# A change to a kernel

A Trainium2 kernel in raw Bass. Each change is traced through the code before it is run; then its result is given, and at the end why.

## The inputs

From the reference program:

~~~python
D_MODEL = 1024
BATCH = 1
SEQ = 512
DEPTH = 2
N_MIXERS = 2
N_RET_LAYERS = (DEPTH + N_MIXERS - 1) // N_MIXERS
N_S5_LAYERS = DEPTH // N_MIXERS
N_MOD = 9
D_FF = 2816
RET_HEADS = 4
RET_QK_DIM = D_MODEL // RET_HEADS
RET_V_DIM = 2 * D_MODEL // RET_HEADS
RET_CHUNK = 128
ROPE_THETA = 10000.0
S5_GROUP = 16
S5_GROUPS = D_MODEL // S5_GROUP
S5_STATE = 64
DT_MIN = 0.001
DT_MAX = 0.1
NORM_EPS = 1e-6
GN_EPS = 1e-5
kernel_name = "hybrid_retention_s5_macaron_adaln"
_drawn_inputs = setup_inputs
def setup_inputs(seed: int = 0) -> dict:
    key = jax.random.key(seed)
    ks = jax.random.split(key, 20)
    D, f32 = D_MODEL, jnp.float32
    G, P, K = S5_GROUPS, S5_STATE, S5_GROUP
    nrm = lambda k, shape, s: jax.random.normal(k, shape, f32) * s
    x = nrm(ks[0], (BATCH, SEQ, D), 1.0)
    c = nrm(ks[1], (BATCH, D), 1.0)
    positions = jnp.broadcast_to(jnp.arange(SEQ, dtype=jnp.int32), (BATCH, SEQ))
    ada_w = nrm(ks[2], (DEPTH, D, N_MOD * D), 0.5 * D ** -0.5)
    ada_b = nrm(ks[3], (DEPTH, N_MOD * D), 0.01)
    norm_g = 1.0 + nrm(ks[4], (DEPTH, 3, D), 0.02)
    ffn_w_in = nrm(ks[5], (DEPTH, 2, D, 2 * D_FF), D ** -0.5)
    ffn_w_out = nrm(ks[6], (DEPTH, 2, D_FF, D), D_FF ** -0.5)
    ret_in_w = 2 * RET_HEADS * RET_QK_DIM + 2 * RET_HEADS * RET_V_DIM
    ret_w_in = nrm(ks[7], (N_RET_LAYERS, D, ret_in_w), D ** -0.5)
    ret_w_out = nrm(ks[8], (N_RET_LAYERS, RET_HEADS * RET_V_DIM, D), (RET_HEADS * RET_V_DIM) ** -0.5)
    s5_a_re = -0.5 + nrm(ks[9], (N_S5_LAYERS, G, P), 0.01)
    s5_a_im = jnp.broadcast_to(math.pi * jnp.arange(P, dtype=f32), (N_S5_LAYERS, G, P))
    s5_b_re = nrm(ks[10], (N_S5_LAYERS, G, P, K), (2 * K) ** -0.5)
    s5_b_im = nrm(ks[11], (N_S5_LAYERS, G, P, K), (2 * K) ** -0.5)
    s5_c_re = nrm(ks[12], (N_S5_LAYERS, G, K, P), (2 * P) ** -0.5)
    s5_c_im = nrm(ks[13], (N_S5_LAYERS, G, K, P), (2 * P) ** -0.5)
    s5_d = nrm(ks[14], (N_S5_LAYERS, D), 1.0)
    s5_log_dt = jax.random.uniform(ks[15], (N_S5_LAYERS, G), f32,
                                   math.log(DT_MIN), math.log(DT_MAX))
    s5_w_glu = nrm(ks[16], (N_S5_LAYERS, D, 2 * D), D ** -0.5)
    final_g = 1.0 + nrm(ks[17], (D,), 0.02)
    return {"x": x, "c": c, "positions": positions,
            "ada_w": ada_w, "ada_b": ada_b, "norm_g": norm_g,
            "ffn_w_in": ffn_w_in, "ffn_w_out": ffn_w_out,
            "ret_w_in": ret_w_in, "ret_w_out": ret_w_out,
            "s5_a_re": s5_a_re, "s5_a_im": s5_a_im,
            "s5_b_re": s5_b_re, "s5_b_im": s5_b_im,
            "s5_c_re": s5_c_re, "s5_c_im": s5_c_im,
            "s5_d": s5_d, "s5_log_dt": s5_log_dt, "s5_w_glu": s5_w_glu,
            "final_g": final_g}
def setup_inputs(seed=0):
    import zlib
    import numpy as np
    out = dict(_drawn_inputs(seed))
    spreads = {}
    factors = {'ada_b': 4.287,
     'norm_g': 5.491,
     's5_a_re': 64.0,
     's5_a_im': 63.312,
     's5_b_re': 64.0,
     's5_b_im': 64.0,
     's5_c_re': 64.0,
     's5_c_im': 64.0,
     's5_log_dt': 64.0,
     'final_g': 8.185}
    for name, (base, spread) in spreads.items():
        noise = np.random.default_rng([zlib.crc32(name.encode()), seed]).standard_normal(out[name].shape)
        drawn = base * np.exp(spread * noise) if base else spread * noise
        out[name] = __import__('jax').numpy.asarray(drawn.astype(out[name].dtype))
    for name, factor in factors.items():
        out[name] = (out[name] * factor).astype(out[name].dtype)
    return out
~~~

## The kernel

This version passes the check below. Parts that the changes do not touch are left out, as marked.

~~~python
from contextlib import ExitStack, contextmanager
import numpy as np
import concourse.bass as bass
from concourse import mybir
F32 = mybir.dt.float32
F32R = mybir.dt.float32r
I32 = mybir.dt.int32
ALU = mybir.AluOpType
ACT = mybir.ActivationFunctionType
P = 128
D = 1024
L = 512
KT = D // P
TT = L // P
FF = 2816
FT = FF // P
N_MOD = 9
HEADS = 4
DV = 2 * D // HEADS
CW = 256
NORM_EPS = 1e-6
GN_EPS = 1e-5
FFN_PAIRS = FT // 2
# ... lines 24 to 26 left out
C_FFN = [0, 66, 100, 142]
C_RET = 34
C_RET_OUT = C_RET + 6 * HEADS
C_GLU = 134
N_CHUNKS = 176
ADA_W = 512
# ... lines 33 to 39 stand in the diff
GB = P // SK
REC = 4 * D
R_WIN, R_MT, R_YS, R_CT, R_ST = 0, D, 2 * D, 3 * D, 3 * D + D // 2
# ... lines 43 to 47 left out
COL_G = 2 * N_MOD * KT
COL_FG = COL_G + 6 * KT
COL_D = COL_FG + KT
# ... lines 51 to 53 left out
        self.eng, self.sem, self.n, self.i, self.per = eng, sem, 0, None, 0
# ... lines 55 to 60 left out
    def wait(self):
        self.eng.wait_ge(self.sem, self.value())
# ... lines 63 to 71 left out
def build(nc, ins, out):
    pos_d = ins["positions"]
    ctx = ExitStack()
    with ctx:
        def sem(name):
            return ctx.enter_context(nc.semaphore(name))
# ... lines 78 to 80 left out
        def sb(name, shape, dt=F32, at=None):
            size = 4 * int(np.prod(shape[1:]))
            if at is None:
                at = place["end"]
                place["end"] = (at + size + 31) // 32 * 32
                assert place["end"] <= nc.sbuf_usable_end, (name, place["end"])
            return nc.alloc_sbuf_tensor_at(name, shape, dt, offset=at)
        HB = 4 * KT * L
        h_at = place["end"]
# ... lines 90 to 96 left out
        s_buf = sb("s_buf", [P, 2, L])
# ... lines 98 to 100 left out
        ident = sb("ident", [P, P])
        ones = sb("ones", [P, 1])
        ones_d = sb("ones_d", [P, 1])
        mods = sb("mods", [P, 2 * N_MOD * KT])
        par = sb("par", [P, 3 * N_MOD * KT])
        csil = sb("csil", [P, KT])
        scale1 = sb("scale1", [P, KT])
        coef = sb("coef", [P, KT])
        ms = sb("ms", [P, TT])
        rstd = sb("rstd", [P, TT])
        mhalf = sb("mhalf", [P, TT])
# ... lines 112 to 115 left out
        sgn, cmask = s5_const[:, 0:1], s5_const[:, 1:1 + NC]
        rho = sb("rho", [P, G])
        g_at = place["end"]
# ... lines 119 to 125 stand in the diff
        pz_at = place["end"]
        pw1, pw2 = sb("pw1", [P, G, SC + 1]), sb("pw2", [P, G, SC + 1])
        pwx1, pwx2 = sb("pwx1", [P, G, SC]), sb("pwx2", [P, G, SC])
# ... lines 129 to 139 left out
        win_out = sb("win_out", [P, D], F32, g_at + 18 * 4 * L)
        lag_out = sb("lag_out", [SK, GB, P], F32, g_at + 20 * 4 * L)
# ... lines 142 to 144 left out
        tb = [sb("tb0", [P, REC], F32, h_at), sb("tb1", [P, REC], F32, h_at + HB)]
        tb += [sb(f"tb{2 + k}", [P, REC], F32, g_at + k * HB) for k in range(4)]
        tables = [*tb, tb[2], tb[3]]
        u = sb("u", [P, KT, L], F32, g_at + 4 * HB)
# ... lines 149 to 152 left out
        x_sb = sb("x_sb", [P, KT, L])
# ... lines 154 to 163 left out
        q_hi, q_lo = g_hi[:, RT + TT:RT + TT + 2, :], g_lo[:, RT + TT:RT + TT + 2, :]
        slots = [s_buf[:, 0], s_buf[:, 1], sq[:, 0], sq[:, 1]]
        gy = [s_buf[:, 0], s_buf[:, 1]]
        y_in = [sq[:, 0], sq[:, 1]]
        x_spill = nc.dram_tensor("x_spill", [P, KT, L], F32, kind="Internal").ap()
        rec = nc.dram_tensor("s5_rec", [KT, P, REC], F32, kind="Internal").ap()
        u_dram = nc.dram_tensor("u_dram", [KT, SC, P, NC], F32, kind="Internal").ap()
        y_dram = nc.dram_tensor("y_dram", [KT, SC, P, NC], F32, kind="Internal").ap()
        ps = ctx.enter_context(nc.psum_tensor("ps", [P, 8, L], F32))
# ... lines 173 to 179 left out
        ada_used, ada_acc_done, ada_summed, mods_done = (
            sem("ada_used"), sem("ada_acc_done"), sem("ada_summed"), sem("mods_done"))
        x_half, tile_done, value_half, stat_part = sem("x_half"), sem("tile_done"), sem("value_half"), sem("stat_part")
        x_done, sq_done, acc_done, stat_done = sem("x_done"), sem("sq_done"), sem("acc_done"), sem("stat_done")
        ms_done, rstd_done, rbc_done = sem("ms_done"), sem("rstd_done"), sem("rbc_done")
        xn_done, hf_done, h_hi_done, h_lo_done = sem("xn_done"), sem("hf_done"), sem("h_hi_done"), sem("h_lo_done")
        silu_done, prod_done, g_hi_done, g_lo_done = (
# ... lines 187 to 192 stand in the diff
        silu_g_done = sem("silu_g_done")
        v_hi_done, v_lo_done = sem("v_hi_done"), sem("v_lo_done")
        score_done, masked, s_hi_done, s_lo_done = sem("score_done"), sem("masked"), sem("s_hi_done"), sem("s_lo_done")
# ... lines 196 to 223 left out
        def _(sp):
# ... lines 225 to 232 left out
            def ffn(f):
                n0 = C_FFN[f]
                a_in, a_out = ADA_AT[f]
                def q_of(Q):
                    return (0, Q + ADA_FIRST) if f == 0 else (1, Q - 14)
                def in_pair(i, n, first, ada):
                    if not first:
                        load(n, 0, ffn_in[f][:, :, bass.ds(i * CW, CW)])
# ... lines 241 to 248 stand in the diff
                        if i == 0:
                            sp.wait_ge(h_lo_done, (HK[NORM_OF[f]] + 1) * KT)
# ... lines 251 to 257 left out
                                sp.wait_ge(c_used, i - 1)
                            sp.dma_start(c_raw[:], ins["s5_c"][i - 1]).then_inc(c_in, 16)
# ... lines 260 to 266 stand in the diff
                with sp.Fori(0, 2) as j:
                    n, k = j * 6 + (n0 + 2 * FFN_PAIRS), 0
                    for dp in range(2):
# ... lines 270 to 272 left out
                        if a_out is not None:
                            Q = j * 2 + (a_out + dp)
                            load_ada(Q, *q_of(Q))
            def retention():
                def head_chunk(h, k):
                    at = (h * CW, h * CW + D, h * DV + 2 * D, h * DV + (2 * D + CW),
                          h * DV + 4 * D, h * DV + (4 * D + CW))[k]
# ... lines 280 to 284 left out
                def head(h):
                    head_chunk(h, 2)
                    head_chunk(h, 3)
                    sp.wait_ge(masked, h * TT + 1)
                    sp.dma_start(decay[:], ins["decay"][bass.ds(h, 1), :, :].rearrange("a p n -> (a p) n")
                                 ).then_inc(decay_in, 16)
                    sp.dma_start(rec[bass.ds(h * 2, 2), :, R_MT:R_MT + D], ins["s5_zero"]).then_inc(rec_zeroed, 16)
# ... lines 292 to 296 left out
                sp.dma_start(x_spill, x_sb[:]).then_inc(spill_done, 16)
# ... lines 298 to 309 left out
                sp.dma_start(x_sb[:], x_spill).then_inc(back_done, 16)
# ... lines 311 to 335 left out
            sp.dma_start(par[:], ins["par"]).then_inc(par_in, 16)
            for pr in range(2):
                sp.dma_start(x_sb[:, 2 * pr:2 * pr + 2], ins["x_t"][:, 2 * pr:2 * pr + 2]).then_inc(x_in[pr], 16)
# ... lines 339 to 346 left out
            retention()
            ffn(1)
# ... lines 349 to 358 stand in the diff
            nc.gpsimd.memset(ones[:], 1.0).then_inc(consts, 1)
            nc.gpsimd.memset(mhalf[:], -0.5).then_inc(consts, 1)
            nc.gpsimd.memset(ones_d[:], 1.0 / D).then_inc(consts, 1)
            nc.gpsimd.memset(rho[:], float(np.e)).then_inc(consts_e, 1)
            pool.wait_ge(consts, 4)
            nc.gpsimd.affine_select(out=ident[:], in_=ident[:], compare_op=ALU.not_equal, fill=1.0, base=0,
                                    pattern=[[-1, P]], channel_multiplier=1).then_inc(consts, 1)
            def norm(k):
                pool.wait_ge(ms_done, k + 1)
                nc.gpsimd.tensor_tensor(rstd[:], ms[:], mhalf[:], ALU.pow).then_inc(rstd_done, 1)
            def retention():
                with pool.Fori(0, HEADS) as h:
                    for I in range(TT):
                        pool.wait_ge(gn_var, h * TT + (I + 1))
                        nc.gpsimd.tensor_tensor(gn[:, I % 2, 1:2], gn[:, I % 2, 0:1], mhalf[:, 0:1],
                                                ALU.pow).then_inc(gn_rstd, 1)
            def s5():
                pool.wait_ge(params_in, 32)
                pool.wait_ge(mods_done, MODS_NEED[5])
# ... lines 378 to 380 left out
                for b in range(KT):
# ... lines 382 to 384 left out
                    nc.gpsimd.tensor_tensor(decays[:].rearrange("p (g c) -> p g c", c=NC),
                                            rho[:, gs].unsqueeze(2).broadcast_to([P, GB, NC]),
                                            cmask.unsqueeze(1).broadcast_to([P, GB, NC]),
                                            ALU.mult).then_inc(decays_done, 1)
# ... lines 389 to 398 left out
            norm(5)
            norm(6)
        @block.scalar
        def _(act):
            st = Steps(act, act_steps)
            copy = lambda o, i: nc.scalar.activation(o, i, ACT.Copy)
            def split_hi(n, k, r=8):
                act.wait_ge(w_landed[k % 2], landed(n, k))
                act.wait_ge(w_used, n)
                copy(w_hi[k % 2][:, 0:HALF, :], w_raw[k % 2][:, 0:HALF, :]).then_inc(w_hi_half, 1)
                copy(w_hi[k % 2][:, HALF:r, :], w_raw[k % 2][:, HALF:r, :]).then_inc(w_hi_done, 1)
            def norm(k, shift, plain=None):
                for t in range(KT):
                    act.wait_ge(xn_done, 1 + KT * k + t + 1)
                    if plain is None:
                        nc.scalar.activation(h_hi[:, t], slots[t % 4], ACT.Identity,
                                             bias=mods[:, shift + t:shift + t + 1]).then_inc(h_hi_done, 1)
                    elif plain == "u":
                        nc.scalar.activation(u[:, t].rearrange("p (j c) -> p c j", j=SC),
                                             slots[t % 4].rearrange("p (c j) -> p c j", j=SC), ACT.Identity,
                                             bias=mods[:, shift + t:shift + t + 1],
                                             scale=scale1[:, t:t + 1]).then_inc(hf_done, 1)
                        if t:
# ... lines 422 to 433 stand in the diff
                              u[:, t].rearrange("p (j c) -> p j c", j=SC)).then_inc(u_out[t], 16)
            def us_load(t):
# ... lines 436 to 443 left out
            def first_tables(j):
                if j == 0:
                    act.wait_ge(tabs_out, 64)
                    act.wait_ge(win_stored, 16 * KT)
                    act.wait_ge(lag_stored, 16 * KT * SC)
                    act.wait_ge(ys_stored, 16 * KT)
                    for b in range(2):
                        act.dma_start(tables[b][:], rec[b]).then_inc(tb_in[b], 16)
            def square(pair, tile):
                act.wait_ge(x_half, pair + 2)
                act.wait_ge(acc_done, pair + 1)
# ... lines 455 to 479 stand in the diff
                    n = i * 2 + n0
                    if not begun:
                        split_hi(n + 1, 1)
                    act.wait_ge(w_used, n + 2)
                    act.wait_ge(g_lo_done, i + (FFN_PAIRS * f + 1))
                    nc.scalar.activation(s_buf[:], ps[:, 0:2], ACT.Silu).then_inc(silu_done, 1)
                    if b is not None:
                        win_copy(b)
                    split_hi(n + 2, 0)
                    act.wait_ge(prod_done, i + (FFN_PAIRS * f + 2))
                    copy(g_hi[:, bass.ds(i * 2, 2), :], s_buf[:]).then_inc(g_hi_done, 1)
                    if b is not None:
                        lag_copy(b)
                        lag_store(b)
                if f == 2:
                    for i in range(ADA_IN):
# ... lines 496 to 498 left out
                        in_pair(i, i - 1 if 0 < i <= KT else None)
                elif f == 0:
                    for i in range(WAVE_AT + 1):
                        in_pair(i, begun=i == 0)
# ... lines 503 to 505 left out
                    nc.scalar.activation(small["tn"], small["x"], ACT.Tanh, scale=0.5).then_inc(wave_done, 1)
# ... lines 507 to 512 left out
                out_phase(n0 + 2 * FFN_PAIRS, FFN_OUT, OUT_PAIRS * (SUB[f] + 1), last,
                          then=(None, tables_store, first_tables, None)[f])
            def win_copy(b):
# ... lines 516 to 518 left out
                copy(win_out[:], ps[:, 4:6].rearrange("p a n -> p (a n)")).then_inc(win_copied, 1)
                act.wait_ge(win_copied, b + 1)
                act.dma_start(rec[b, :, R_WIN:R_WIN + D], win_out[:]).then_inc(win_stored, 16)
            def lag_copy(b):
# ... lines 523 to 528 left out
                copy(lag_out[:], ps[0:SK, 6:8].rearrange("p a (g n) -> p (a g) n", n=P)).then_inc(lag_copied, 1)
# ... lines 530 to 536 left out
            def retention():
# ... lines 538 to 541 left out
                with act.Fori(0, HEADS) as h:
                    n = h * 6 + C_RET
                    split_hi(n + 2, 2)
                    for k in range(2):
                        act.wait_ge(rot_done, h * 2 + (k + 1))
                        copy((q_hi, k_hi)[k][:, 0:2, :], s_buf[:]).then_inc(rot_hi_done, 1)
# ... lines 548 to 562 left out
                    act.wait_ge(s_lo_done, h * TT + TT)
                    act.wait_ge(o_turned, h * TT + (TT + 1))
# ... lines 565 to 568 left out
                    for pr in range(2):
                        act.wait_ge(gated, h * 2 + (pr + 1))
                        copy(g_hi[:, bass.ds(h * TT + 2 * pr, 2), :], o_t[:, 2 * pr:2 * pr + 2, :]).then_inc(a_hi_done, 1)
# ... lines 572 to 576 left out
            def turned_output(h, I):
                act.wait_ge(o_turned, h * TT + (I + 2))
                copy(o_t[:, :, I * P:(I + 1) * P], ps[:, 3].rearrange("p (t n) -> p t n", t=TT)).then_inc(o_t_done, 1)
            def scores_hi(h, I):
                act.wait_ge(masked, h * TT + (I + 2))
                W = (I + 1) * P
                copy(s_hi[:, 0:W], s_buf[:, 1, 0:W]).then_inc(s_hi_done, 1)
            def s5():
# ... lines 585 to 588 left out
                def y_hi(b):
                    act.wait_ge(yt_in[b % 2], 16 * (b // 2 + 1))
                    copy(h_hi[:, b], y_in[b % 2]).then_inc(a5_hi, 1)
# ... lines 592 to 604 left out
                for dp in range(OUT_PAIRS):
# ... lines 606 to 610 left out
                    A(s_buf[:], ps[:, GLU_GATE[dp % 2]], ACT.Sigmoid).then_inc(gate_done, 1)
# ... lines 612 to 618 left out
            for pr in range(2, OUT_PAIRS):
                act.dma_start(x_sb[:, 2 * pr:2 * pr + 2], ins["x_t"][:, 2 * pr:2 * pr + 2]).then_inc(x_in[pr], 16)
# ... lines 621 to 625 left out
            nc.scalar.activation(csil[:], par[:, COL_C:COL_C + KT], ACT.Silu).then_inc(csil_done, 1)
            for pr in range(OUT_PAIRS):
                act.wait_ge(x_in[pr], 16)
                nc.scalar.activation(squares[:, 2 * pr:2 * pr + 2], x_sb[:, 2 * pr:2 * pr + 2],
                                     ACT.Square).then_inc(sq_done, 1)
            for k in range(2):
                act.wait_ge(w_landed[k], 16)
                copy(w_hi[k][:], w_raw[k][:]).then_inc(w_hi_done, 1)
            for t in range(KT):
                act.wait_ge(mods_ready, t + 1)
                act.wait_ge(xn_done, 1 + t + 1)
                nc.scalar.activation(h_hi[:, t], slots[t % 4], ACT.Identity, bias=mods[:, t:t + 1]).then_inc(h_hi_done, 1)
            ffn(0)
            norm(1, 3 * KT)
            retention()
            out_phase(C_RET_OUT, RET_OUT, OUT_PAIRS * 2, begun=True)
            norm(2, 6 * KT)
            ffn(1)
            act.wait_ge(tabs_out, 64)
            norm(3, 9 * KT)
            ffn(2)
            split_hi(C_GLU + 1, 1)
            norm(4, 12 * KT, "u")
# ... lines 649 to 655 stand in the diff
            V = nc.vector
            def split_lo(n, k, r=8):
                dve.wait_ge(w_hi_half, n + 2)
# ... lines 659 to 663 left out
            def ada_terms(raw, c0, into, first):
                for t in range(raw.shape[1]):
                    c = csil[:, c0 + t:c0 + t + 1]
                    if first and t == 0:
                        st(V.tensor_scalar(into, raw[:, t], c, None, ALU.mult))
                    else:
                        st.wait()
                        st(V.scalar_tensor_tensor(out=into, in0=raw[:, t], scalar=c, in1=into,
                                                  op0=ALU.mult, op1=ALU.add))
# ... lines 673 to 680 left out
            def ada_bias(Q):
                dve.wait_ge(ada_summed, Q + (ADA_FIRST + 1))
                at = bass.ds(Q * 4 + 4 * ADA_FIRST, 4)
                V.tensor_tensor(mods[:, at], ps[:, 6, 0:4], par[:, at], ALU.add).then_inc(mods_done, 1)
            def add_square(pair, t):
                dve.wait_ge(sq_done, 2 * pair + t - 3)
                st.wait()
                st(V.tensor_tensor(acc[:], acc[:], sq[:, t], ALU.add))
            def sum_done():
# ... lines 690 to 706 stand in the diff
                dve.wait_ge(rbc_done, k + 1)
                shift = (l * N_MOD + 3 * s) * KT
                st.wait()
                for t in range(KT):
                    if t >= 2:
                        if kind == "h":
                            norm_lo(k, t - 2, shift)
# ... lines 714 to 723 stand in the diff
                        V.tensor_tensor(slots[t % 4], x_sb[:, t], ps[:, 5], ALU.mult).then_inc(xn_done, 1)
# ... lines 725 to 730 stand in the diff
            def norm_lo(k, t, shift):
                dve.wait_ge(h_hi_done, HK[k] * KT + t + 1)
                V.scalar_tensor_tensor(out=h_lo[:, t], in0=slots[t % 4], scalar=mods[:, shift + t:shift + t + 1],
                                       in1=raw_f32(h_hi[:, t]), op0=ALU.add, op1=ALU.subtract).then_inc(h_lo_done, 1)
            def begin():
                st(V.memset(acc[:], 0.0))
                for pr in range(OUT_PAIRS):
                    dve.wait_ge(sq_done, pr + 1)
                    for t in range(2):
                        st.wait()
                        st(V.tensor_tensor(acc[:], acc[:], squares[:, 2 * pr + t], ALU.add))
# ... lines 742 to 774 left out
                dve.wait_ge(stat_done, 1)
                V.tensor_scalar(ms[:], ps[:, 4, 0:TT], 1.0 / D, NORM_EPS, ALU.mult, ALU.add).then_inc(ms_done, 1)
# ... lines 777 to 791 left out
                dve.sem_inc(mods_done, ADA_FIRST)
            def set_coef(l, s, factor, need):
                dve.wait_ge(mods_done, need)
# ... lines 795 to 802 left out
            def out_phase(n0, chunks, pair0, last=False, ada=None, begun=False, slot=None):
                m = len(chunks)
                def body(j, last, begun=False):
                    n = j * (2 * m) + n0
                    for dp in range(2):
                        for c in range(m):
                            k = dp * m + c
                            if not (last and k == 2 * m - 1) and not (begun and k == 0):
                                split_lo(n + (k + 1), k + 1, chunks[(c + 1) % m])
                            if ada is not None and c == 1:
                                ada_step(j * 2 + (ada + dp))
                            if slot is not None:
                                slot(j, dp * m + c)
                        pair = j * 2 + (pair0 + dp)
                        dve.wait_ge(tile_done, pair - TILES_LESS[pair0 // OUT_PAIRS])
                        residual(j, dp, 0)
                        add_square(pair, 0)
                        dve.wait_ge(w_used, n + (k + 2))
                        residual(j, dp, 1)
                        if ada is not None:
                            ada_bias(j * 2 + (ada + dp))
                        if (j, dp) != (1, 1):
                            add_square(pair, 1)
                        sum_done()
                body(0, False, begun)
                body(1, last)
            def ffn(f, last=False):
                n0 = C_FFN[f]
                a_in, a_out = ADA_AT[f]
                def in_pair(i, ada, early=None, parts=(None, None, None), begun=False):
                    n = i * 2 + n0
                    if not begun:
                        split_lo(n + 1, 1)
                    if ada:
                        ada_step(i + a_in)
                    if early:
                        early(i - 1)
                    if parts[0]:
                        parts[0]()
                    split_lo(n + 2, 0)
                    if parts[1]:
                        parts[1]()
                    dve.wait_ge(w_used, n + 3)
                    dve.wait_ge(silu_done, i + (FFN_PAIRS * f + 2))
                    V.tensor_tensor(s_buf[:], s_buf[:], ps[:, 2:4], ALU.mult).then_inc(prod_done, 1)
                    if ada:
                        ada_bias(i + a_in)
                    dve.wait_ge(g_hi_done, i + (FFN_PAIRS * f + 1))
                    V.tensor_tensor(g_lo[:, bass.ds(i * 2, 2), :], s_buf[:], raw_f32(g_hi[:, bass.ds(i * 2, 2), :]),
                                    ALU.subtract).then_inc(g_lo_done, 1)
                    if parts[2]:
                        parts[2]()
                ada = a_in is not None
                if f == 0:
                    by_pair = ((None, None, None), (s5_angles, s5_halves, None), (None, None, s5_rotation),
                               (s5_decay, s5_factors, s5_turns), (s5_power(0), s5_power(1), s5_power(2)),
# ... lines 859 to 865 stand in the diff
                    for i in range(ADA_IN):
                        if i == KT + 1:
                            dve.wait_ge(lag_done, KT)
                        in_pair(i, False, s5_lag_rows if 0 < i <= KT else None)
                        if i < KT:
                            s5_inputs(i)
# ... lines 872 to 878 stand in the diff
            tt = lambda o, a, b, op: st(V.tensor_tensor(o, a, b, op))
            ts = lambda o, a, x, y, f, g: st(V.tensor_scalar(o, a, x, y, f, g))
            M, A_, Sb = ALU.mult, ALU.add, ALU.subtract
# ... lines 882 to 993 left out
            def s5_double(j, k):
# ... lines 995 to 998 left out
                if k == 0:
                    if j == 0:
                        dve.wait_ge(w_used, C_FFN[1] + 2 * FFN_PAIRS + 1)
# ... lines 1002 to 1063 left out
            def reduce_turns(ang, cnt):
                turn, magic = 2 * np.pi, 1.5 * 2.0 ** 23
                parts, rest = [], turn
# ... lines 1067 to 1082 left out
            def angles():
# ... lines 1084 to 1094 left out
                V.tensor_scalar(sq[:, 1], sq[:, 1], float(np.float32(np.pi / 2)), None, ALU.add).then_inc(ang_done, 1)
            def retention():
# ... lines 1097 to 1099 left out
                with st.loop(HEADS, 12 + 8) as h:
# ... lines 1101 to 1137 left out
                    dve.wait_ge(o_t_done, h * TT + (TT + 1))
                    for pr, gate in enumerate((s_buf, sq)):
                        dve.wait_ge(silu_g_done, h * 2 + (pr + 2))
                        V.tensor_tensor(o_t[:, 2 * pr:2 * pr + 2, :], o_t[:, 2 * pr:2 * pr + 2, :], gate[:],
                                        ALU.mult).then_inc(gated, 1)
# ... lines 1143 to 1153 left out
            def normed(h, I):
# ... lines 1155 to 1162 left out
                V.tensor_scalar(gn[:, I % 2, 0:1], bn[:, 1, 1:2], GN_EPS, None, ALU.add).then_inc(gn_var, 1)
                dve.wait_ge(gn_rstd, E + 1)
                dve.wait_ge(o_turned, E + 1)
                V.tensor_scalar(o_n, pv, bn[:, 1, 0:1], gn[:, I % 2, 1:2],
                                ALU.subtract, ALU.mult).then_inc(o_normed, 1)
# ... lines 1168 to 1253 left out
            norm(1, 0, 1)
# ... lines 1255 to 1257 left out
            out_phase(C_RET_OUT, RET_OUT, OUT_PAIRS * 2, begun=True)
            norm(2, 0, 2)
            ffn(1)
            norm(3, 1, 0)
            ffn(2)
            norm(4, 1, 1, "u")
# ... lines 1264 to 1270 stand in the diff
                nc.tensor.matmul(o, wl, xh, start=start, stop=False)
                nc.tensor.matmul(o, wh, xl, start=False, stop=False)
                return nc.tensor.matmul(o, wh, xh, start=False, stop=stop)
            def chunk_by_tile(n, k, xh, xl, r0, r, bank, first, half):
                pe.wait_ge(w_lo_half, n + 2)
                s = k % 2
                for c in range(2):
                    o = ps[:, bank[c] if isinstance(bank, tuple) else bank + c]
                    for t in range(r):
                        if c == 0 and t == HALF:
                            pe.wait_ge(w_lo_done, n + 2)
                        m = mm3(o, w_hi[s][:, t, c * P:(c + 1) * P], w_lo[s][:, t, c * P:(c + 1) * P],
                                xh[:, r0 + t], xl[:, r0 + t], first and t == 0, t == r - 1)
# ... lines 1284 to 1310 left out
            def ada_sum(Q):
                pe.wait_ge(ada_acc_done, Q + (ADA_FIRST + 1))
                pe.wait_ge(mods_done, Q + ADA_FIRST)
                for c in range(4):
                    m = nc.tensor.matmul(ps[:, 6, c:c + 1], ada_acc[:, c * P:(c + 1) * P], ones[:, 0:1],
                                         start=True, stop=True)
                m.then_inc(ada_summed, 1)
            def sum_squares(k):
                pe.wait_ge(acc_done, OUT_PAIRS * (k + 1) + 1)
                for t in range(TT):
                    m = nc.tensor.matmul(ps[:, 4, t:t + 1], acc[:, t * P:(t + 1) * P], (ones_d if k else ones)[:, 0:1],
                                         start=True, stop=True)
                if k:
                    m.then_inc(stat_part, 1)
                    pe.wait_ge(sq_done, 2 * OUT_PAIRS * k + OUT_PAIRS)
                    for t in range(TT):
                        m = nc.tensor.matmul(ps[:, 5, t:t + 1], sq[:, 1, t * P:(t + 1) * P], ones_d[:, 0:1],
                                             start=True, stop=True)
                m.then_inc(stat_done, 1)
            def spread_roots(k):
                pe.wait_ge(rstd_done, k + 1)
# ... lines 1332 to 1335 left out
            def begin():
# ... lines 1337 to 1350 left out
                sum_squares(0)
# ... lines 1352 to 1355 left out
                for t in range(KT):
# ... lines 1357 to 1360 left out
                    for k in range(2):
                        for c in range(2):
                            at = slice(c * P, (c + 1) * P)
                            m = mm3(ps[:, 2 * k + c], w_hi[k][:, t, at], w_lo[k][:, t, at], h_hi[:, t], h_lo[:, t],
# ... lines 1365 to 1386 stand in the diff
                        for c, r in enumerate(chunks):
                            k = dp * m + c
                            if heads:
                                pe.wait_ge(a_lo_done, 1 + HEADS * (c + 1))
                            if c == m - 1 and g_all is not None:
                                pe.wait_ge(g_lo_done, g_all)
                            if c == m - 1:
# ... lines 1394 to 1401 stand in the diff
                hk = HK[NORM_OF[f]] * KT
                def in_pair(i, ada, b=None):
                    pe.wait_ge(silu_done, i + (FFN_PAIRS * f + 1))
                    first_chunk(i * 2 + n0, 0, 0, hk)
                    if b is not None:
                        turn_inputs(b)
                    pe.wait_ge(prod_done, i + (FFN_PAIRS * f + 1))
                    chunk(i * 2 + (n0 + 1), 1, h_hi, h_lo, 0, 8, 2, True, True)
                    if b is not None:
                        lags(b)
                    if ada:
                        ada_sum(i + a_in)
                if f == 2:
                    for i in range(ADA_IN):
                        in_pair(i, False, i - 1 if 0 < i <= KT else None)
# ... lines 1417 to 1427 stand in the diff
                    pe.wait_ge(win_copied, b)
                for g in range(GB):
                    m = nc.tensor.transpose(ps[:, 4 + g // 4, (g % 4) * P:(g % 4 + 1) * P],
                                            xs[:, g].rearrange("p j k -> p (j k)"), ident[:])
                m.then_inc(xs_turned, 1)
            def lags(b):
# ... lines 1434 to 1438 left out
                for g in range(GB):
# ... lines 1440 to 1442 left out
                    m = nc.tensor.matmul(ps[0:SK, bank, at:at + SK], ident[0:SK, 0:SK], d_diag[:, b * GB + g],
                                         start=False, stop=True)
                m.then_inc(lag_done, 1)
            def retention():
                hk = HK[1] * KT
                with pe.Fori(0, HEADS) as h:
                    n = h * 6 + C_RET
                    first_chunk(n, 0, 0, hk)
                    pe.wait_ge(o_t_done, h * TT + 1)
# ... lines 1452 to 1492 left out
            def weighted(h, I):
                pe.wait_ge(s_lo_done, h * TT + (I + 1))
# ... lines 1495 to 1498 left out
            def turn(h, I):
                pe.wait_ge(o_normed, h * TT + (I + 1))
                pe.wait_ge(o_t_done, h * TT + (I + 1))
# ... lines 1502 to 1504 left out
            def scores(h, I):
                Q = slice(I * P, (I + 1) * P)
# ... lines 1507 to 1572 left out
            norm(1)
            retention()
            out_phase(C_RET_OUT, RET_OUT, OUT_PAIRS * 2, g_hi, g_lo, heads=True)
            norm(2)
            ffn(1)
            norm(3)
            ffn(2)
            norm(4)
# ... lines 1581 to 1587 stand in the diff
TILES_LESS = {1: 3, 2: 3, 3: 3, 4: 3, 6: 7}
HK = {0: 0, 1: 1, 2: 2, 3: 3, 5: 4}
MODS_NEED = {0: 4, 1: 18, 2: 18, 3: 32, 4: 36, 5: 36}
def landed(n, k):
    return (n - k % 2) * 8 + 16
_INS = ["x_t", "par", "ada_first", "positions", "ada_w", "ffn_w_in", "ffn_w_out", "ret_w_in", "ret_w_out",
        "s5_a", "s5_b", "s5_c", "s5_diag", "s5_log_dt", "s5_w_glu"]
PERM = (np.arange(KT)[:, None, None] * P + np.arange(GB)[None, None, :] * SK + np.arange(SK)[None, :, None]).reshape(D)
def lay_out(inputs):
    a = {n: np.asarray(v) for n, v in inputs.items()}
    r = dict(a)
    wide = lambda w, parts, axis: np.concatenate(
        [np.take(p, PERM, axis) for p in np.split(w, parts, axis)], axis)
    r["x_t"] = a["x"][0][:, PERM].T.reshape(KT, P, L).transpose(1, 0, 2)
    r["ada_w"] = wide(a["ada_w"], N_MOD, 2)
    r["ada_first"] = r["ada_w"][0][:, :2 * D].reshape(KT, P, 2, KT, P).transpose(3, 1, 0, 2, 4)
    r["par"] = np.concatenate([t.reshape(-1, P) for t in (
        wide(a["ada_b"], N_MOD, 1), a["norm_g"][..., PERM], a["final_g"][PERM], a["s5_d"][..., PERM], a["c"])], 0).T
# ... lines 1606 to 1645 left out
~~~

## The check

Each version is built for the chip and then run in the instruction-level simulator with its race detector on. The run must end, and the outputs must be finite and agree with the reference within bounds. A version can fail by a data race, a semaphore race, a deadlock, NaN or inf, wrong values, a read of memory that it has not written, or a refusal by the build. The simulator fills memory that was never written with NaN and refuses most reads of bytes that still belong to an earlier tile. The race detector takes semaphore waits and drains, with what follows from them, as order. Queue order serves between TensorE's matmuls and transposes, except in the row-tile case below; on another engine it does not order a compute instruction's write after an earlier compute instruction's read, whatever the distance. It also counts as data races, when nothing orders them, two engines on one PSUM bank and 32-partition quadrant, reads included; two matmuls from different row tiles of one tiling mode into one bank and quadrant; and two Pool instructions in which different Q7 cores both read or both write the same 16 partitions, the cores being counted from each operand's start partition. A wait on an engine's compute instruction covers its earlier compute instructions. Most reads of SBUF or PSUM bytes last written under another tensor's name are refused, padding included.

## Change 1, to the kernel above

~~~diff
--- before.py
+++ after.py
@@ -33,7 +33,7 @@
 ADA_FIRST = 4
 HF = {4: 0, 6: KT}
 ADA_IN = FFN_PAIRS - 1
-ADA_AT = {0: (0, 10), 1: (14, 24), 2: (None, 28), 3: (None, None)}
+ADA_AT = {0: (-1, 10), 1: (14, 24), 2: (None, 28), 3: (None, None)}
 G, NS, SK = 64, 64, 16
 SC = P // SK
 NC = L // SC
@@ -119,7 +119,7 @@
         g_hi = sb("g_hi", [P, FT, L], F32R)
         gl_at = place["end"]
         g_lo = sb("g_lo", [P, FT, L], F32R)
-        x_tok = sb("x_tok", [P, TT, D], F32, g_at)
+        x_tok = sb("x_tok", [P, TT, D], F32, h_at)
         squares = sb("squares", [P, KT, L], F32, g_at)
         ada_first = sb("ada_first", [P, KT, KT, 2, P], F32, g_at + HB)
         sm = sb("sm", [P, len(SMALL), G], F32, g_at + 5 * HB)
@@ -187,6 +187,7 @@
             sem("silu_done"), sem("prod_done"), sem("g_hi_done"), sem("g_lo_done"))
         spill_done, back_done = sem("spill_done"), sem("back_done")
         y_turned, y_copied, stored = sem("y_turned"), sem("y_copied"), sem("stored")
+        y_last, scaled_act, scaled_dve = sem("y_last"), sem("scaled_act"), sem("scaled_dve")
         dve_steps, act_steps = sem("dve_steps"), sem("act_steps")
         ang_done, trig_done, rot_in = sem("ang_done"), sem("trig_done"), sem("rot_in")
         rot_done, rot_hi_done, rot_lo_done = sem("rot_done"), sem("rot_hi_done"), sem("rot_lo_done")
@@ -241,8 +242,6 @@
                         load(n + 1, 1, ffn_in[f][:, :, bass.ds(i * CW + FF, CW)])
                     if ada:
                         load_ada(i + a_in, *q_of(i + a_in))
-                if f == 0:
-                    in_pair(0, 0, True, True)
                 if f == 2:
                     for i in range(ADA_IN):
                         in_pair(i, i * 2 + n0, False, False)
@@ -260,7 +259,7 @@
                 else:
                     with sp.Fori(1 if f == 0 else 0, ADA_IN) as i:
                         in_pair(i, i * 2 + n0, False, a_in is not None)
-                in_pair(ADA_IN, n0 + 2 * ADA_IN, False, False)
+                in_pair(ADA_IN, n0 + 2 * ADA_IN, False, f == 0)
                 if f == 2:
                     sp.wait_ge(lag_done, KT)
                     sp.wait_ge(ys_stored, 16 * KT)
@@ -349,10 +348,12 @@
             ffn(2)
             s5()
             ffn(3)
-            sp.wait_ge(y_copied, KT)
             out_v = out.rearrange("b (t p) n -> p (b t) n", p=P)
-            sp.dma_start(out_v, x_tok[:]).then_inc(stored, 16)
-            sp.wait_ge(stored, 16)
+            for i in range(TT // 2):
+                for scaled, t in ((scaled_dve, i), (scaled_act, TT // 2 + i)):
+                    sp.wait_ge(scaled, i + 1)
+                    sp.dma_start(out_v[:, t], x_tok[:, t]).then_inc(stored, 16)
+            sp.wait_ge(stored, 16 * TT)
         @block.gpsimd
         def _(pool):
             nc.gpsimd.memset(ident[:], 0.0).then_inc(consts, 1)
@@ -422,12 +423,22 @@
                             u_store(k, t - 1)
                         if t >= 4:
                             us_load(t - 4)
-                    else:
-                        nc.scalar.activation(slots[t % 4], slots[t % 4], ACT.Identity,
-                                             scale=par[:, COL_FG + t:COL_FG + t + 1]).then_inc(hf_done, 1)
-                        act.wait_ge(y_turned, t + 1)
-                        copy(x_tok[:, :, t * P:(t + 1) * P],
-                             ps[:, t % 2, :].rearrange("p (t n) -> p t n", t=TT)).then_inc(y_copied, 1)
+            def final_gain(t):
+                if t >= 2:
+                    act.wait_ge(y_turned, t - 1)
+                nc.scalar.activation(s_buf[:, t % 2], x_sb[:, t], ACT.Identity,
+                                     scale=par[:, COL_FG + t:COL_FG + t + 1]).then_inc(hf_done, 1)
+            def final_copy(t):
+                act.wait_ge(y_turned, t + 1)
+                copy(x_tok[:, :, t * P:(t + 1) * P],
+                     ps[:, 5 + t % 2, :].rearrange("p (t n) -> p t n", t=TT)).then_inc(y_copied, 1)
+            def final_scale():
+                act.wait_ge(y_copied, KT - 1)
+                act.wait_ge(y_last, 1)
+                act.wait_ge(rstd_done, 7)
+                for t in range(TT // 2, TT):
+                    nc.scalar.activation(x_tok[:, t], x_tok[:, t], ACT.Identity,
+                                         scale=rstd[:, t:t + 1]).then_inc(scaled_act, 1)
             def u_store(k, t):
                 act.wait_ge(hf_done, HF[k] + t + 1)
                 act.dma_start(u_dram[t].rearrange("j p c -> p j c"),
@@ -455,25 +466,31 @@
                 nc.scalar.activation(sq[:, 0:1], x_sb[:, bass.ds(tile, 1)], ACT.Square).then_inc(sq_done, 1)
                 act.wait_ge(x_done, pair + 2)
                 nc.scalar.activation(sq[:, 1:2], x_sb[:, bass.ds(tile + 1, 1)], ACT.Square).then_inc(sq_done, 1)
-            def out_phase(n0, chunks, pair0, last=False, begun=False, then=None):
+            def out_phase(n0, chunks, pair0, final=False, begun=False, then=None):
                 m = len(chunks)
-                def body(j, last, begun=False):
+                def body(j, begun=False):
                     n = j * (2 * m) + n0
                     for dp in range(2):
                         for c in range(m):
                             k = dp * m + c
-                            if not (last and k == 2 * m - 1) and not (begun and k == 0):
+                            if not (final and j and k == 2 * m - 1) and not (begun and k == 0):
                                 nr = chunks[(c + 1) % m]
                                 split_hi(n + (k + 1), k + 1, nr)
+                            if final and c == 1 and j * 2 + dp:
+                                for t in range(2):
+                                    final_copy(j * 4 + 2 * dp - 2 + t)
                         square(j * 2 + (pair0 + dp), j * 4 + 2 * dp)
-                if last or begun or then:
+                        if final:
+                            for t in range(2):
+                                final_gain(j * 4 + 2 * dp + t)
+                if final or begun or then:
                     for j in range(2):
-                        body(j, last and j == 1, begun and j == 0)
+                        body(j, begun and j == 0)
                         if then:
                             then(j)
                 else:
                     with act.Fori(0, 2) as j:
-                        body(j, False)
+                        body(j)
             def ffn(f, last=False):
                 n0 = C_FFN[f]
                 def in_pair(i, b=None, begun=False):
@@ -649,7 +666,8 @@
             s5()
             norm(5, 15 * KT)
             ffn(3, True)
-            norm(6, 0, "out")
+            final_copy(KT - 2)
+            final_scale()
         @block.vector
         def _(dve):
             st = Steps(dve, dve_steps)
@@ -690,17 +708,12 @@
                 st.wait()
                 dve.sem_inc(acc_done, 1)
             def norm(k, l, s, kind="h"):
-                if kind != "out":
-                    dve.wait_ge(mods_done, MODS_NEED[k])
-                    c = (l * N_MOD + 3 * s + 1) * KT
-                    g = COL_G + (3 * l + s) * KT
-                    st(V.scalar_tensor_tensor(out=scale1[:], in0=mods[:, c:c + KT], scalar=1.0, in1=par[:, g:g + KT],
-                                              op0=ALU.add, op1=ALU.mult))
-                dve.wait_ge(stat_part, k)
-                st(V.tensor_scalar(ms[:], ps[:, 4, 0:TT], NORM_EPS, None, ALU.add))
-                st.wait()
-                dve.wait_ge(stat_done, k + 1)
-                V.tensor_tensor(ms[:], ms[:], ps[:, 5, 0:TT], ALU.add).then_inc(ms_done, 1)
+                dve.wait_ge(mods_done, MODS_NEED[k])
+                c = (l * N_MOD + 3 * s + 1) * KT
+                g = COL_G + (3 * l + s) * KT
+                st(V.scalar_tensor_tensor(out=scale1[:], in0=mods[:, c:c + KT], scalar=1.0, in1=par[:, g:g + KT],
+                                          op0=ALU.add, op1=ALU.mult))
+                mean_square(k)
                 st(V.memset(acc[:], 0.0))
                 if kind == "u":
                     split_lo(C_GLU + 1, 1)
@@ -714,10 +727,8 @@
                     if t >= 4:
                         if kind == "h":
                             dve.wait_ge(h_lo_done, HK[k] * KT + t - 3)
-                        elif kind == "u":
+                        else:
                             dve.wait_ge(hf_done, HF[k] + t - 3)
-                        else:
-                            dve.wait_ge(y_turned, t - 3)
                     if kind == "h":
                         norm_mult(t)
                     else:
@@ -725,6 +736,23 @@
                 if kind == "h":
                     norm_lo(k, KT - 2, shift)
                     norm_lo(k, KT - 1, shift)
+            def mean_square(k):
+                dve.wait_ge(stat_part, k)
+                st(V.tensor_scalar(ms[:], ps[:, 4, 0:TT], NORM_EPS, None, ALU.add))
+                st.wait()
+                dve.wait_ge(stat_done, k + 1)
+                V.tensor_tensor(ms[:], ms[:], ps[:, 5, 0:TT], ALU.add).then_inc(ms_done, 1)
+            def final_norm(k):
+                mean_square(k)
+                dve.wait_ge(y_turned, KT)
+                t = KT - 1
+                V.tensor_copy(x_tok[:, :, t * P:(t + 1) * P],
+                              ps[:, 5 + t % 2, :].rearrange("p (t n) -> p t n", t=TT)).then_inc(y_last, 1)
+                dve.wait_ge(y_last, 1)
+                dve.wait_ge(y_copied, KT - 1)
+                dve.wait_ge(rstd_done, k + 1)
+                for t in range(TT // 2):
+                    V.tensor_scalar(x_tok[:, t], x_tok[:, t], rstd[:, t:t + 1], None, ALU.mult).then_inc(scaled_dve, 1)
             def norm_mult(t):
                 V.scalar_tensor_tensor(out=slots[t % 4], in0=x_sb[:, t], scalar=scale1[:, t:t + 1], in1=ps[:, 5],
                                        op0=ALU.mult, op1=ALU.mult).then_inc(xn_done, 1)
@@ -859,7 +887,7 @@
                                (s5_power(3), s5_power(4), s5_power(5)), (s5_power(6), s5_power(7), s5_reversed(0)),
                                (s5_reversed(1), s5_signed, None))
                     for i, parts in enumerate(by_pair):
-                        in_pair(i, ada, parts=parts, begun=i == 0)
+                        in_pair(i, ada and i > 0, parts=parts, begun=i == 0)
                     with st.loop(ADA_IN - len(by_pair), 8, len(by_pair)) as i:
                         in_pair(i, ada)
                 elif f == 2:
@@ -872,7 +900,7 @@
                 else:
                     with st.loop(ADA_IN, 8 if ada else 0) as i:
                         in_pair(i, ada)
-                in_pair(ADA_IN, False)
+                in_pair(ADA_IN, f == 0)
                 set_coef(f // 2, 2 * (f % 2), 0.5, (14, 28, 32, 36)[f])
                 out_phase(n0 + 2 * FFN_PAIRS, FFN_OUT, OUT_PAIRS * (SUB[f] + 1), last, a_out,
                           slot=s5_table if f == 1 else None)
@@ -1264,7 +1292,7 @@
             s5()
             norm(5, 1, 2)
             ffn(3, True)
-            norm(6, 0, 0, "out")
+            final_norm(6)
         @block.tensor
         def _(pe):
             def mm3(o, wh, wl, xh, xl, start, stop):
@@ -1365,22 +1393,20 @@
                                     t == 0, t == KT - 1)
                         if t == KT - 1:
                             m.then_inc(w_used, 1)
-                ada_sum(0)
-            def norm(k, kind="h"):
+            def norm(k):
                 sum_squares(k)
                 spread_roots(k)
-                if kind == "out":
-                    for t in range(KT):
-                        pe.wait_ge(hf_done, HF[k] + t + 1)
-                        if t >= 2:
-                            pe.wait_ge(y_copied, t - 1)
-                        for j in range(TT):
-                            m = nc.tensor.transpose(ps[:, t % 2, j * P:(j + 1) * P],
-                                                    slots[t % 4][:, j * P:(j + 1) * P], ident[:])
-                        m.then_inc(y_turned, 1)
-            def out_phase(n0, chunks, pair0, xh, xl, ada=None, g_all=None, heads=False):
+            def final_turn(t):
+                pe.wait_ge(hf_done, HF[6] + t + 1)
+                if t >= 2:
+                    pe.wait_ge(y_copied, t - 1)
+                for j in range(TT):
+                    m = nc.tensor.transpose(ps[:, 5 + t % 2, j * P:(j + 1) * P],
+                                            s_buf[:, t % 2, j * P:(j + 1) * P], ident[:])
+                m.then_inc(y_turned, 1)
+            def out_phase(n0, chunks, pair0, xh, xl, ada=None, g_all=None, heads=False, final=False):
                 m = len(chunks)
-                with pe.Fori(0, 2) as j:
+                def body(j):
                     n = j * (2 * m) + n0
                     for dp in range(2):
                         pe.wait_ge(x_done, j * 2 + (pair0 + dp))
@@ -1394,8 +1420,17 @@
                                 chunk_by_tile(n + k, k, xh, xl, 8 * c, r, 2 * dp, False, tile_done)
                             else:
                                 chunk(n + k, k, xh, xl, 8 * c, r, 2 * dp, c == 0, False)
+                            if final and c == 0 and j * 2 + dp:
+                                for t in range(2):
+                                    final_turn(j * 4 + 2 * dp - 2 + t)
                         if ada is not None:
                             ada_sum(j * 2 + (ada + dp))
+                if final:
+                    for j in range(2):
+                        body(j)
+                else:
+                    with pe.Fori(0, 2) as j:
+                        body(j)
             def ffn(f):
                 n0 = C_FFN[f]
                 a_in, a_out = ADA_AT[f]
@@ -1417,11 +1452,11 @@
                 else:
                     with pe.Fori(1 if f == 0 else 0, ADA_IN) as i:
                         in_pair(i, a_in is not None)
-                in_pair(ADA_IN, False)
+                in_pair(ADA_IN, f == 0)
                 pe.wait_ge(silu_done, FFN_PAIRS * (f + 1) + 1)
                 pe.wait_ge(g_lo_done, FFN_PAIRS * (f + 1))
                 out_phase(n0 + 2 * FFN_PAIRS, FFN_OUT, OUT_PAIRS * (SUB[f] + 1), g_hi, g_lo, a_out,
-                          FFN_PAIRS * (f + 1) + 1)
+                          FFN_PAIRS * (f + 1) + 1, final=f == 3)
             def turn_inputs(b):
                 pe.wait_ge(xs_done, b + 1)
                 if b:
@@ -1581,7 +1616,9 @@
             s5()
             norm(5)
             ffn(3)
-            norm(6, "out")
+            final_turn(KT - 2)
+            sum_squares(6)
+            final_turn(KT - 1)
 NORM_OF = {0: 0, 1: 2, 2: 3, 3: 5}
 SUB = {0: 0, 1: 2, 2: 3, 3: 5}
 HALF = KT // 2
~~~

### Trace

1. The hunks in order.
 - `ADA_AT[0]` goes from (0, 10) to (-1, 10).
 - `x_tok` moves from `g_at` to `h_at`.
 - New semaphores: `y_last`, `scaled_act`, `scaled_dve`.
 - SP drops `in_pair(0, 0, True, True)`, gives pair 10 of FFN 0 an ada load, and stores the output in four DMAs.
 - ACT loses the "out" norm branch and gains `final_gain`, `final_copy` (banks 5 and 6) and `final_scale`. `out_phase` takes `final`, and the tail becomes `final_copy(KT - 2)`, `final_scale()`.
 - DVE gets `mean_square` and `final_norm`, and ada moves off pair 0 and onto pair 10.
 - PE drops `ada_sum(0)`, `spread_roots(6)` and the old transposes from slots into banks 0 and 1. It gains `final_turn` (`s_buf` into banks 5 and 6), an unrolled final `out_phase`, and a tail of `final_turn(6)`, `sum_squares(6)`, `final_turn(7)`.

2. Ada shift: is any Q skipped or doubled? ADA_IN = 10. SP's loop runs i = 1..9 with Q = i - 1 = 0..8, and pair 10 gives Q = 9. In the removed call, `first` is True and both weight loads sit under `if not first`, so only `load_ada(0)` goes. DVE: `ada and i > 0` skips pair 0, `by_pair` covers i = 1..7 (Q 0..6), the loop i = 8, 9 (Q 7, 8), and pair 10 Q = 9. PE: loop Q = 0..8, then 9. `set_coef` needs `mods_done` 14 = 4 + 10, reached by `ada_bias(9)` ahead of it on DVE. The out phase starts at Q = 10. The counts agree; the body of `load_ada` is left out, but its Q sequence is unchanged.

3. `x_tok` at `h_at`: 4·1024·4 = 16 KiB = HB, so it covers the first HB bytes from `h_at`, where `tb0` also starts. Do live readers remain? FFN 3's out phase reads `g_hi` and `g_lo`. The last `h_hi` reads are PE's in-phase chunks. `final_copy(0)` waits `y_turned` 1, incremented by a later PE instruction, and a wait covers the earlier ones. The table users of `tb0` end before norm 5. Each `x_tok` column block is written under its own name before scaling: blocks 0..6 by ACT, 7 by DVE. That closes.

4. `final_gain`. For t = 0, 1 it follows `square`, which waits `x_half` and `x_done` at pair + 2, so both `x_sb` tiles are written. Those waits also cover DVE's earlier `s_buf` reads in the in phase. For t = 2, `act.wait_ge(y_turned, t - 1)` asks for 1, the transpose of tile 0 out of the same half. For t = 7 it asks for 6. `hf_done` starts at HF[6] = 8 and PE asks for 8 + t + 1. The reuse is guarded.

5. Can the new interleaving hang? At j = 0, dp = 1, PE runs chunk n+3, then `final_turn(0)` and `final_turn(1)`, which need `final_gain(0)` and `(1)`. ACT reaches those after `split_hi(n+3)` and pair 0's square, fed by chunks already issued. ACT's `final_copy(0)` and `(1)` come after `split_hi(n+5)` and need only those turns. At j = 1, dp = 0, `final_turn(2)` asks `y_copied` 1 and `final_turn(3)` asks 2, both supplied. At j = 1, dp = 1, `final_turn(4)` and `(5)` ask 3 and 4, given by the copies of tiles 2 and 3. At the tail `final_turn(6)` asks 5 and `final_turn(7)` asks 6, which `final_copy(4)` and `(5)` provide. No cycle shows.

6. PSUM use inside the out phase. Chunks accumulate into `2 * dp` and the next bank, so 0..3. Transposes go to `5 + t % 2`: even t to bank 5, odd t to bank 6. Norm 5's broadcast in bank 5 was read before `xn_done`, hence before the out phase. From t = 2 a new write to the same bank waits `y_copied, t - 1`, the copy of tile t - 2. Sound for the turns among themselves.

7. The tail: does `sum_squares(6)` stay out of banks 5 and 6? Its printed lines, unchanged, are `ps[:, 4, t:t + 1]` from `acc`, then under `if k:` `m = nc.tensor.matmul(ps[:, 5, t:t + 1], sq[:, 1, t * P:(t + 1) * P], ...)`. So it writes bank 5, columns 0..3, on all 128 partitions. Just before it PE runs `final_turn(6)`, whose target is `ps[:, 5 + 6 % 2, ...]` = bank 5, columns 0..511. ACT's `final_copy(6)` reads the whole of bank 5.

8. Does some wait put that copy before the bank 5 matmuls? The waits in `sum_squares(6)` are `acc_done` 4·7 + 1 = 29 and `sq_done` 2·4·6 + 4 = 52. `acc_done` comes from DVE after its additions. `sq_done` 52 is the second square of pair 3 on ACT. ACT's order is square(pair 3), `final_gain(6)`, `final_gain(7)`, `final_copy(6)`, so the 52nd square precedes the copy and says nothing of it. The copy waits `y_turned` 7, incremented by the last transpose of tile 6, after which PE goes straight into `sum_squares`. The only `y_copied` wait nearby is `final_turn(7)`'s 6, after the matmuls, and it covers tile 5. Nothing makes PE await `y_copied` 7.

9. The consequence: PE writes `ps[:, 5, 0:4]` while ACT may read the same words and the same bank and quadrants. The Trainium skill's PSUM page says that the hardware neither arbitrates nor stalls such an overlap between two engines. TensorE order puts the transposes before the matmuls, but does not bind ACT. DVE's `mean_square` then reads `ps[:, 5, 0:TT]` after `stat_done` 7, with no order against ACT's read either; `y_copied` is only waited later, in `final_norm`. Values are at risk too: if the matmuls win, columns 0..3 of tile 6 carry sums of squares.

10. Remaining places. `final_norm` copies tile 7 from bank 6 after `y_turned` 8. `final_scale` waits `y_copied` 7, `y_last` 1 and `rstd_done` 7, and `rstd` column t belongs to token block t, matching `x_tok[:, t]`. SP stores each block after its own scaling semaphore. All are ordered.

11. Weighing: one fault stands, the statistic matmuls into bank 5 against the copy of tile 6 out of it. No semaphore orders them on any schedule, and the race detector works from that order, so a report is expected before any comparison of values. Wrong values would be the secondary outcome. The forecast is a data race.

Verdict before the run: it fails with a data race (chance of passing: 3 in 100).

### Result

The version failed with a data race.

~~~text
PsumBankConflict: PSUM bank conflict (core 0): Activation READ(ps) and the earlier PE WRITE(ps) both use PSUM bank 5, partitions 0-31, and nothing orders them: the earlier instruction is PE instruction #9752 and engine Activation is only synchronized with PE instructions through #9744.
Prior Instruction I-11333 :  PE Matmult out=[dt.float32@ps_set+2563:[[4096, 128], [1, 1]]] in=[dt.float32@ones_d_63_set:[[1, 128], [1, 1]], dt.float32@sq_59_set+896:[[1024, 128], [1, 128]]] start_tensor_calc=True stop_tensor_calc=True tile_size=(128, 128) tile_position=(0, 0)  update:S[stat_done]++1
Current Instruction I-2441 : ACT Activation wait:S[y_turned]>=7 out=[dt.float32@x_tok_79_set+768:[[4096, 128], [1024, 4], [1, 128]]] in=[dt.float32@ps_set+2560:[[4096, 128], [1, 512]], 0, 1, 0] func=ActivationFunctionType.Copy  update:S[y_copied]++1
~~~

## Trying a fix

Steps 7 to 9 found this: the Activation READ waiting `y_turned` 7 is `final_copy(6)`, and PE Matmult I-11333, updating `stat_done`, is the last bank 5 matmul of `sum_squares(6)`. PE must await `y_copied` 7 first; waiting there covers DVE's bank 5 read through `stat_done` too.

~~~diff
--- before.py
+++ after.py
@@ -1618,4 +1618,5 @@
             ffn(3)
             final_turn(KT - 2)
+            pe.wait_ge(y_copied, KT - 1)
             sum_squares(6)
             final_turn(KT - 1)
~~~

`y_copied` 7 comes from `final_copy(6)`, which needs only `y_turned` 7, given by `final_turn(6)` ahead of the new wait, so no cycle forms. The bank 5 matmuls then follow ACT's read, and `mean_square` follows both through `stat_done` 7. `final_turn(7)` writes bank 6 as before. The remaining risk is a later fault in the scaling or the stores, which the first run never reached; their printed waits look complete. Chance of passing: 90 in 100.

The patched version passed the check.

The run confirms that waiting for `y_copied` 7 removes the overlap; the patched version was not run on a chip. It cures the fault with more order than needed: the bank 4 matmuls also wait, though they do not touch bank 5. "PE must await" is too strong, as separate banks would do. "needs only `y_turned` 7" omits `final_gain(7)`, ahead in ACT's queue with its wait for 6, already supplied.

## Why change 1 failed

Two engines on one PSUM bank and quadrant need an order between them: the rule stands in the check and in the Trainium skill's PSUM page. Before the change the transposes used banks 0 and 1, after the statistics.

A chip could meet the fault too: by the same page nothing arbitrates, so overlap raises `PSUM_COLLISION`; if the four bank 5 matmuls finish first, each replaces one of columns 0..3 of the bank before the copy.

The trace in hindsight. Step 8 decided it, with step 7's bank arithmetic.

Step 8, "The only `y_copied` wait nearby is `final_turn(7)`'s 6": false, since `final_turn(6)` waits for 5 just before `sum_squares(6)`, as step 5 says; it covers tile 4, so the finding holds.

Step 9, "carry sums of squares": loose, since the operand is `ones_d`, so the columns would hold tile 7's sums of squares divided by 1024.

Step 11, "one fault stands": an undercount, since step 9 had found a second unordered pair, DVE's bank 5 read against ACT's copy, and the check counts reads too. The one wait orders both pairs.

Step 2 rests partly on the left-out body of `load_ada`; step 3's claim about the table users rests on left-out lines.

To carry over. When work on PSUM is moved next to other work, list the banks and 32-partition quadrants that each uses, and wherever two engines share one, look for a wait, direct or through another engine, that orders their accesses; a wait on an earlier instruction of the copying engine does not cover a later copy.
